# A change to a kernel

A Trainium2 kernel in Tile. Each change is traced through the code before it is run; then its result is given, and at the end why.

## The inputs

From the reference program:

~~~python
D_MODEL = 2048
BATCH = 1
SEQ = 1024
DEPTH = 1
W_A = D_MODEL // 2
DH_A = 128
H_A = W_A // DH_A
D_C = D_MODEL // 8
H_IDX = 16
D_IDX = 64
TOPK_MAX = 256
Q_BLOCK = 128
W_M = D_MODEL - W_A
H_M = 4
DV_M = W_M // H_M
DK_M = DV_M // 2
CONV_W = 4
CHUNK = 64
N_BUCKETS = 32
MAX_DIST = 128
ALPHA = (2 * DEPTH) ** 0.25
BETA = (8 * DEPTH) ** -0.25
LN_EPS = 1e-5
SPLITS = (
    W_A,
    D_C,
    W_A,
    H_IDX * D_IDX,
    D_IDX,
    H_IDX,
    H_M * DK_M,
    H_M * DK_M,
    W_M,
    H_M,
    H_M,
    W_M,
    W_M,
)
N_COLS = sum(SPLITS)
kernel_name = 'hymba_dsa_mlstm_deepnorm'
_drawn_inputs = setup_inputs
def setup_inputs(seed: int = 0) -> dict:
    key = jax.random.key(seed)
    ks = jax.random.split(key, 20)
    f32 = jnp.float32
    nrm = lambda k, s, sc: jax.random.normal(k, s, f32) * sc
    return {
        'x': nrm(ks[0], (BATCH, SEQ, D_MODEL), 1.0),
        'w_in': nrm(ks[1], (DEPTH, D_MODEL, N_COLS), D_MODEL ** -0.5),
        'b_igate': nrm(ks[2], (DEPTH, H_M), 0.1),
        'b_fgate': jnp.linspace(3.0, 6.0, H_M, dtype=f32)[None] + nrm(ks[3], (DEPTH, H_M), 0.1),
        'kv_norm_g': 1.0 + nrm(ks[4], (DEPTH, D_C), 0.02),
        'w_uk': nrm(ks[5], (DEPTH, H_A, DH_A, D_C), D_C ** -0.5),
        'w_uv': nrm(ks[6], (DEPTH, H_A, D_C, DH_A), D_C ** -0.5),
        'idx_k_ln_g': 1.0 + nrm(ks[7], (DEPTH, D_IDX), 0.02),
        'idx_k_ln_b': nrm(ks[8], (DEPTH, D_IDX), 0.02),
        'rel_bias': nrm(ks[9], (N_BUCKETS, H_A), 0.5),
        'conv_w': nrm(ks[10], (DEPTH, CONV_W, 2 * H_M * DK_M), CONV_W ** -0.5),
        'conv_b': nrm(ks[11], (DEPTH, 2 * H_M * DK_M), 0.01),
        'mh_norm_g': 1.0 + nrm(ks[12], (DEPTH, W_M), 0.02),
        'w_out': nrm(ks[13], (DEPTH, W_A + W_M, D_MODEL), BETA * (W_A + W_M) ** -0.5),
        'ln_g': 1.0 + nrm(ks[14], (DEPTH, D_MODEL), 0.02),
        'ln_b': nrm(ks[15], (DEPTH, D_MODEL), 0.02),
    }
def setup_inputs(seed=0):
    import zlib
    import numpy as np
    out = dict(_drawn_inputs(seed))
    spreads = {}
    factors = {'b_igate': 64.0,
     'kv_norm_g': 34.225,
     'idx_k_ln_g': 8.0,
     'idx_k_ln_b': 8.0,
     'rel_bias': 5.226,
     'conv_b': 8.0,
     'mh_norm_g': 147.903,
     'ln_g': 21.59,
     'ln_b': 21.318}
    for name, (base, spread) in spreads.items():
        noise = np.random.default_rng([zlib.crc32(name.encode()), seed]).standard_normal(out[name].shape)
        drawn = base * np.exp(spread * noise) if base else spread * noise
        out[name] = __import__('jax').numpy.asarray(drawn.astype(out[name].dtype))
    for name, factor in factors.items():
        out[name] = (out[name] * factor).astype(out[name].dtype)
    return out
~~~

## The kernel

This version passes the check below. Parts that the changes do not touch are left out, as marked.

~~~python
import math
from contextlib import ExitStack
from types import SimpleNamespace
import numpy as np
import concourse.bass as bass
import concourse.tile as tile
from concourse import mybir
F32 = mybir.dt.float32
F32R = mybir.dt.float32r
BF16 = mybir.dt.bfloat16
I32 = mybir.dt.int32
AF = mybir.ActivationFunctionType
OP = mybir.AluOpType
PSUM = bass.MemoryType.PSUM
DRAM = bass.MemoryType.DRAM
P = 128
T = 1024
D = 2048
KT = D // P
H_A = 8
DH = 128
D_C = 256
H_IDX = 16
D_IDX = 64
TOPK = 256
H_M = 4
DV = 256
# ... lines 28 to 30 left out
N_BUCKETS = 32
# ... lines 32 to 35 left out
O_QA, O_C, O_ZA, O_QI, O_KI, O_WI = 0, 1024, 1280, 2304, 3328, 3392
O_QM, O_KM, O_VM, O_I, O_F, O_OM, O_ZM = 3408, 3920, 4432, 5456, 5460, 5464, 6488
G_QI = 0
G_ZA = 8
G_QA = 16
G_HEAD = 24
NG = 48
M_C, M_KI, M_WI, M_IF, NM = 0, 256, 320, 336, 344
S_LNG, S_LNB, S_BI, S_BF, S_KVG, S_CONV, S_MHG = 0, 1, 2, 3, 4, 6, 46
NS = 54
# ... lines 46 to 52 stand in the diff
AHEAD, LAG = 1, 2
def group_columns():
    cols = np.zeros((NG, P), np.int64)
    r = np.arange(P)
    for j in range(8):
        cols[G_QI + j] = O_QI + j * P + r
        cols[G_ZA + j] = O_ZA + j * P + r
        cols[G_QA + j] = O_QA + j * P + r
    for h in range(H_M):
        g = G_HEAD + 6 * h
        for j in range(2):
            cols[g + 2 + 2 * j] = O_OM + h * DV + j * P + r
            cols[g + 3 + 2 * j] = O_ZM + h * DV + j * P + r
# ... lines 66 to 68 left out
def t5_far_onehot():
    half = N_BUCKETS // 2
# ... lines 71 to 73 left out
    large = half + (np.log(nf / np.float32(half)) / np.float32(math.log(MAX_DIST / half))
                    * np.float32(N_BUCKETS - half)).astype(np.int32)
    bucket = np.where(n < half, n, np.minimum(large, N_BUCKETS - 1))
# ... lines 77 to 80 left out
def kernel_body(ctx, tc, a, out):
    nc = tc.nc
    vec, act, pool, pe, sync = nc.vector, nc.scalar, nc.gpsimd, nc.tensor, nc.sync
    def split(hi, lo, src):
        act.copy(hi, src)
        vec.tensor_tensor(lo, src, hi.bitcast(F32), op=OP.subtract)
    def mm3(ps, ah, al, bh, bl, start, stop):
        pe.matmul(ps, ah, bh, start=start, stop=False)
        pe.matmul(ps, ah, bl, start=False, stop=False)
        return pe.matmul(ps, al, bh, start=False, stop=stop)
    def refine_rsqrt(y, var, t):
        vec.reciprocal(y, t)
        vec.tensor_tensor(t, y, y, op=OP.mult)
        vec.scalar_tensor_tensor(out=t, in0=var, scalar=EPS, in1=t, op0=OP.add, op1=OP.mult)
        vec.tensor_scalar(t, t, -0.5, 1.5, op0=OP.mult, op1=OP.add)
        vec.tensor_tensor(y, y, t, op=OP.mult)
    cp = ctx.enter_context(tc.tile_pool(name="cp", bufs=1))
    dp = ctx.enter_context(tc.tile_pool(name="dp", bufs=1, space=DRAM))
# ... lines 99 to 107 left out
    def urgent():
        return tc.high_priority(offset=W_PRIO)
    one_col = cp.tile([P, 4, 2], F32, name="one_col")
    zero_col = cp.tile([P, 4, 2], F32, name="zero_col")
    vec.memset(zero_col, 0.0)
    vec.memset(one_col, 0.0)
    vec.memset(one_col[:, :, 0:1], 1.0)
    def small(j, p=P):
        return smalls[0:p, j:j + 1]
    gate_a = dp.tile([8, P, T], F32, name="gate_a")
# ... lines 118 to 123 stand in the diff
    bias_d = dp.tile([H_A, NV], F32, name="bias_d")
    vec_d = dp.tile([P, H_A, NV], F32, name="vec_d")
    mask_d = [dp.tile([P, (t + 1) * P], BF16, name=f"mask_d{t}") for t in range(8)]
    def bcast_rows(ap):
        return bass.AP(tensor=ap.tensor, offset=ap.offset, ap=[[0, P]] + list(ap.ap))
    sp = ctx.enter_context(tc.tile_pool(name="sp", bufs=1))
    wp = ctx.enter_context(tc.tile_pool(name="wp", bufs=1))
    def s4(name, shape=(P, T), dt=F32):
        return sp.tile(list(shape), dt, name=name, tag="s4", bufs=S4)
# ... lines 133 to 139 stand in the diff
            split(wh, wl, raw)
        return wh, wl
    ph = ctx.enter_context(ExitStack())
# ... lines 143 to 150 stand in the diff
        raw = s4("xraw")
        n = 2 if k == 0 else 1
# ... lines 153 to 167 stand in the diff
        for k0 in range(0, KT, CK):
            wh, wl = load_w(a["wg"][g, :, k0:k0 + CK, :], W_PRIO)
            for k in range(CK):
# ... lines 171 to 191 stand in the diff
    mi = [s4("mi", (P, min(3, 8 - 3 * i), NM)) for i in range(3)]
# ... lines 193 to 203 stand in the diff
                vec.tensor_copy(narrow(t), ps[:, 0:NM])
            else:
                act.copy(narrow(t), ps[:, 0:NM])
    first = [G_QI, G_ZA]
    whole = {g: pp.tile([P, T], F32, name="pj") for g in first}
    acc = {g: [whole[g][:, s] for s in halves] for g in first}
    tok = [bank("pj0") for _ in range(4)]
    for k0, n in ((0, 1), (1, 3), (4, 4), (8, 4)):
        ws = {}
        for k in range(k0, k0 + n):
            if k == 0:
                ws[G_QI] = load_w(a["wg"][G_QI, :, 0:1, :], 0)
            load_x(k)
            for g in first:
                if g not in ws:
                    ws[g] = load_w(a["wg"][g, :, k0:k0 + n, :], W_PRIO if k0 else 0)
                project(acc[g], ws[g][0][:, k - k0], ws[g][1][:, k - k0], k)
            wm = load_w(a["wm"][k], W_PRIO if k0 else 0)
# ... lines 222 to 226 left out
    for k in range(12, 16):
        wm = load_w(a["wm"][k], W_PRIO)
# ... lines 229 to 232 left out
    for g in first:
        wh, wl = load_w(a["wg"][g, :, 12:16, :], W_PRIO)
        for k in range(12, 16):
            project(acc[g], wh[:, k - 12], wl[:, k - 12], k)
    tok = [bank("pj0") for _ in range(4)]
    for k in range(KT):
        wm = load_w(a["wm"][k], W_PRIO)
        for t in range(4):
            project_narrow(tok[t], t + 4, *wm, k)
    def index_queries(ps):
        qa = s4("qa", (P, T - W0), F32R)
        qb = s4("qb", (P, T - W0), F32R)
        with urgent():
            act.copy(qa[0:64], ps[0:64, W0:T])
            act.copy(qb[64:128], ps[64:128, W0:T])
            vec.tensor_tensor(qa[64:128], ps[0:64, W0:T], qa[0:64].bitcast(F32), op=OP.subtract)
            vec.tensor_tensor(qb[0:64], ps[64:128, W0:T], qb[64:128].bitcast(F32), op=OP.subtract)
        return qa, qb
    q_first = index_queries(whole[G_QI])
    gate_attention(0, whole[G_ZA])
    for t in range(4):
        store_narrow(t + 4, tok[t])
    n = len(marks)
    nxt = group(G_ZA + 1)
# ... lines 257 to 265 left out
    vec.scalar_tensor_tensor(out=tt8, in0=mv8[:, :, 0], scalar=-1.0, in1=rs8, op0=OP.mult, op1=OP.mult)
# ... lines 267 to 273 left out
    with tc.high_priority(offset=I_PRIO), tc.issue_after(marks[n + 7].ins):
# ... lines 275 to 292 left out
    with tc.high_priority(offset=I_PRIO), tc.issue_after(marks[n + 11].ins):
# ... lines 294 to 312 left out
    def gates():
        R4 = (H_M, T)
        def ch(ap):
# ... lines 316 to 320 left out
        vec.tensor_scalar(frow, frow, small(S_BF, H_M), None, op0=OP.add)
        vec.scalar_tensor_tensor(out=neg, in0=frow, scalar=-1.0, in1=frow, op0=OP.mult, op1=OP.min)
# ... lines 323 to 328 left out
        vec.tensor_scalar(w1, e, 1.0, 1.0, op0=OP.add, op1=OP.subtract)
        vec.tensor_tensor(w1, e, w1, op=OP.subtract)
        vec.tensor_tensor(w1, w1, neg, op=OP.mult)
        vec.tensor_tensor(ln, ln, w1, op=OP.add)
        lf = frow
        vec.scalar_tensor_tensor(out=lf, in0=frow, scalar=0.0, in1=ln, op0=OP.min, op1=OP.subtract)
# ... lines 335 to 338 left out
        vec.tensor_tensor_scan(out=b, data0=keep, data1=lf, initial=0.0, op0=OP.mult, op1=OP.add)
        u = ln
        vec.scalar_tensor_tensor(out=u, in0=irow, scalar=small(S_BI, H_M), in1=b,
                                 op0=OP.add, op1=OP.subtract)
# ... lines 343 to 345 left out
        vec.tensor_tensor_scan(out=R, data0=keep, data1=u, initial=0.0, op0=OP.add, op1=OP.max)
# ... lines 347 to 353 left out
        vec.tensor_tensor(dc, mp, rl, op=OP.subtract)
# ... lines 355 to 359 left out
        vec.tensor_tensor(ch(it), mp.unsqueeze(2).broadcast_to([H_M, NCH, L]), ch(R), op=OP.subtract)
# ... lines 361 to 365 left out
        wg = frow
        vec.tensor_tensor(ch(wg), ch(u), rl.unsqueeze(2).broadcast_to([H_M, NCH, L]), op=OP.subtract)
        act.activation(st[32:32 + H_M], wg, AF.Exp)
        vec.tensor_tensor(b, b, R, op=OP.add)
        act.activation(st[64:64 + H_M], b, AF.Exp, scale=-1.0)
        return st
    def gate_columns(st):
        for half in range(2):
            ps = bank("gt")
            for c in range(4):
                cc = half * 4 + c
                pe.transpose(ps[:, c * 96:(c + 1) * 96], st[:, cc * L:(cc + 1) * L], ident[0:96, 0:96])
            vec.tensor_copy(gcol[:, half * 4:half * 4 + 4],
                            ps[:, 0:384].rearrange("p (c k h) -> p c k h", k=3, h=32)[:, :, :, 0:H_M])
# ... lines 380 to 412 left out
    def count(th, op):
        for t in range(2, 8):
            junk = s4("junk", (P, T), BF16)[:, 0:(t + 1) * P]
            vec.tensor_scalar(junk, sc[t], 0.0 if th is None else th[:, t - 2:t - 1], 0.0,
                              op0=op, op1=OP.add, accum_out=cnt[:, t - 2:t - 1])
# ... lines 418 to 422 left out
        vec.scalar_tensor_tensor(out=cand, in0=sel, scalar=1 << bit, in1=sgn,
                                 op0=OP.bitwise_or, op1=OP.bitwise_xor)
        count(cand.bitcast(F32), OP.is_ge)
        vec.tensor_scalar(take, cnt, TOPK - 0.5, float(1 << bit), op0=OP.is_ge, op1=OP.mult)
        vec.tensor_tensor(sel, sel, take, op=OP.bitwise_or)
    need = cp.tile([P, 6], F32, name="need")
    def search_rest():
        vec.tensor_tensor(thr.bitcast(I32), sel, sgn, op=OP.bitwise_xor)
        count(thr, OP.is_gt)
        vec.tensor_scalar(need, cnt, -1.0, float(TOPK), op0=OP.mult, op1=OP.add)
    def select(t):
        if True:
            w = (t + 1) * P
            col = slice(t - 2, t - 1)
# ... lines 437 to 439 left out
            vec.tensor_tensor_scan(out=pre, data0=ones[:, 0:1].broadcast_to([P, w]), data1=eq, initial=0.0,
                                   op0=OP.mult, op1=OP.add)
# ... lines 442 to 446 left out
            vec.tensor_scalar(m, pre, -BIG, BIG, op0=OP.mult, op1=OP.add)
# ... lines 448 to 450 left out
    def search(n):
        for _ in range(n):
            if steps:
                steps.pop(0)()
# ... lines 455 to 457 left out
    sync.dma_start(rb, a["rel_bias"])
    vb = s4("vb", (H_A, NV))
    for i in range(2):
        ps = bank("vb")[0:H_A, 0:NV // 2]
        s = slice(i * NV // 2, (i + 1) * NV // 2)
        pe.matmul(ps, rb, oh[:, s], start=True, stop=True)
        vec.tensor_copy(vb[:, s], ps)
# ... lines 465 to 516 stand in the diff
            for c in range(4):
                pe.transpose(ps[:, c * P:(c + 1) * P], hs[half][:, c, j * P:(j + 1) * P], ident)
            vec.tensor_tensor(sg[:, halves[half]], ps, sg[:, halves[half]], op=OP.mult)
        sync.dma_start(y_d[8 + 2 * h + j], sg)
    def mlstm_half(h, half, n, q, k):
        s = halves[half]
        ri = s4("ri", (P, 2, 512))
        sync.dma_start(ri, bcast_rows(rows_d[h, :, s]))
        pool.affine_select(out=ri[:, 0].rearrange("p (c l) -> p c l", l=L),
                           in_=ri[:, 0].rearrange("p (c l) -> p c l", l=L),
                           compare_op=OP.is_ge, fill=BIG, base=0,
                           pattern=[[0, 4], [1, L]], channel_multiplier=-1)
        pq = s4("pq", (P, 2, 512))
        for c in range(4):
            cs = slice(c * L, (c + 1) * L)
            act.activation(pq[:, 0, cs], ri[:, 0, cs], AF.Exp, scale=-1.0,
                           bias=gcol[:, half * 4 + c, 0, h:h + 1])
        with after(n):
            pt = bank("ktp")
            for c in range(4):
                cs = slice((half * 4 + c) * L, (half * 4 + c + 1) * L)
                pe.transpose(pt[:, c * P:(c + 1) * P], k[:, cs], ident)
            ps = bank("s")
            for c in range(4):
                cs = slice((half * 4 + c) * L, (half * 4 + c + 1) * L)
                pe.matmul(ps[:, c * L:(c + 1) * L], k[:, cs], q[:, cs], start=True, stop=True)
        kw = s4("kw", (P, 4, DK))
        vec.tensor_tensor(kw, pt.rearrange("p (c d) -> p c d", d=DK),
                          gcol[:, half * 4:half * 4 + 4, 1, h:h + 1].broadcast_to([P, 4, DK]),
                          op=OP.mult)
        vec.tensor_tensor(pq[:, 0], ps, pq[:, 0], op=OP.mult)
        vec.tensor_tensor(pq[:, 1], q[:, s], ri[:, 1], op=OP.mult)
        pqh, pql = s4("pqh", (P, 2, 512), F32R), s4("pql", (P, 2, 512), F32R)
        split(pqh, pql, pq)
# ... lines 551 to 583 stand in the diff
                cc = half * 4 + c
                cs = slice(c * L, (c + 1) * L)
                v = vh[:, c], vl[:, c]
                m = n + C_0 + C_D * c
                pn = bank("num")[:, 0:DV + 2]
                with after(m):
                    mm3(pn, pqh[:, 0, cs], pql[:, 0, cs], *v, True, cc == 0)
                    if cc:
                        mm3(pn, pqh[:, 1, cs], pql[:, 1, cs], sh, sl, False, True)
                act.copy(num[:, c], pn[:, 0:DV + 1])
                if cc == NCH - 1:
                    break
                pu = bank("up")[:, 0:DV + 2]
                with after(m):
                    mm3(pu, kws[:, 0, c], kws[:, 1, c], *v, True, True)
                if cc == 0:
                    state = sp.tile([P, DV + 2], F32, name="state")
                    vec.tensor_copy(state, pu)
                else:
                    vec.scalar_tensor_tensor(out=state, in0=state, scalar=dec[:, h, cc:cc + 1], in1=pu,
                                             op0=OP.mult, op1=OP.add)
                sh = sp.tile([P, DV + 2], F32R, name="sh")
                sl = sp.tile([P, DV + 2], F32R, name="sl")
                split(sh, sl, state)
            st = sp.tile([P, 4, 6], F32, name="st6", bufs=2)
            mv = sp.tile([P, 4, 2], F32, name="mv", bufs=2)
            for c in range(4):
                vec.bn_stats(st[:, c], num[:, c, 0:DV])
                vec.bn_aggr(mv[:, c], st[:, c])
            def c4(name):
                return sp.tile([P, 4], F32, name=name, bufs=2)
            den, rd, rs, tt, vv = c4("den"), c4("rd"), c4("rs"), c4("tt"), c4("vv4")
            mean, var = mv[:, :, 0], mv[:, :, 1]
            vec.scalar_tensor_tensor(out=den, in0=num[:, :, DV], scalar=-1.0, in1=num[:, :, DV],
                                     op0=OP.mult, op1=OP.max)
            vec.tensor_tensor(den, den, gcol[:, half * 4:half * 4 + 4, 2, h], op=OP.max)
            vec.reciprocal(rd, den)
            vec.tensor_tensor(vv, rd, rd, op=OP.mult)
            vec.tensor_tensor(vv, vv, var, op=OP.mult)
            act.activation(tt, vv, AF.Sqrt, bias=eps)
            refine_rsqrt(rs, vv, tt)
            vec.tensor_tensor(rs, rs, rd, op=OP.mult)
            vec.scalar_tensor_tensor(out=tt, in0=mean, scalar=-1.0, in1=rs, op0=OP.mult, op1=OP.mult)
            for c in range(4):
# ... lines 628 to 634 stand in the diff
            raw = s4("craw2")
            sync.dma_start(raw, c_d[j])
            ch.append(s4("ch", dt=F32R))
            cl.append(s4("cl", dt=F32R))
            split(ch[j], cl[j], raw)
        return ch, cl
    def keys(h):
        uh, ul = load_w(a["w_uk"][h], A_PRIO)
        if h % 2:
            kh = ap.tile([P, T], F32R, name="kh", bufs=1)
            kl = ap.tile([P, T], F32R, name="kl", bufs=1)
        else:
            kh = s4("kh", dt=F32R)
            kl = s4("kl", dt=F32R)
        for half in range(2):
            s = halves[half]
            ps = bank("kps")
            for c in range(2):
                mm3(ps, uh[:, c], ul[:, c], ch[c][:, s], cl[c][:, s], c == 0, c == 1)
            split(kh[:, s], kl[:, s], ps)
        return kh, kl
    def queries(h):
        raw = s4("qraw")
        sync.dma_start(raw, qa_d[h])
        qh = s4("qh", dt=F32R)
# ... lines 660 to 672 stand in the diff
    HT = T // 2
    yh, yl = {}, {}
    def load_y(q, half, pool_):
        with tc.high_priority(offset=O_PRIO):
            i = half, q
# ... lines 678 to 684 stand in the diff
        ap = ph.enter_context(tc.tile_pool(name="ap", bufs=2))
        def head_inputs(h):
            tb = ap.tile([P, 640], F32, name="tb")
            src = vec_d[:, h]
            sync.dma_start(tb, bass.AP(tensor=src.tensor, offset=src.offset + 127,
                                       ap=[[H_A * NV - 1, P], [1, 640]]))
            gt = ap.tile([P, T], F32, name="gt")
# ... lines 692 to 694 left out
        diagonal = [[ap.tile([P, 512], F32R, name=f"{n}{i}", bufs=1) for n in ("dh", "dl")] for i in range(2)]
# ... lines 696 to 700 left out
        for t in range(8):
            w = max((t + 1) * P, 256)
            m = ap.tile([P, w], BF16, name=f"mask{t}", bufs=1)
# ... lines 704 to 709 left out
            mask.append(m)
        def values(hp):
            uh, ul = load_w(a["w_uv"][hp], A_PRIO)
            vh, vl = [], []
            for b2 in range(4):
                ps = bank("vps", (P, 2, 256))
                for b in range(2):
                    s = slice((2 * b2 + b) * P, (2 * b2 + b + 1) * P)
                    for c in range(2):
                        mm3(ps[:, b], ch[c][:, s], cl[c][:, s], uh[:, c], ul[:, c], c == 0, c == 1)
                vh.append(ap.tile([P, 2, 256], F32R, name=f"vh{b2}", bufs=1))
                vl.append(ap.tile([P, 2, 256], F32R, name=f"vl{b2}", bufs=1))
                split(vh[b2], vl[b2], ps)
            return vh, vl
        def weights(p, qk, tb):
            kh, kl, qh, ql = qk
            pr = []
            for t in (2 * p, 2 * p + 1):
                w = max((t + 1) * P, 256)
                n = 1 if w <= 512 else 2
                ws = w // n
                lg = ap.tile([P, T], F32, name="lg", bufs=6)
                nm = ap.tile([P, 512], F32, name="nm", bufs=3)
                off = 384 if t == 0 else 512 - ws
                pool.tensor_tensor(nm[:, 0:ws], mask[t][:, w - ws:w], tb[:, off:off + ws], op=OP.add)
                mn = ap.tile([P, n], F32, name="mn", bufs=6)
                for i in range(n):
                    s = slice(i * ws, (i + 1) * ws)
                    ps = lp.tile([P, 512], F32, name="lps")[:, 0:ws]
                    qs = slice(t * P, (t + 1) * P)
                    last_logit[0] = mm3(ps, qh[:, qs], ql[:, qs], kh[:, s], kl[:, s], True, True)
                    vec.tensor_tensor_reduce(
                        out=lg[:, s], in0=ps, in1=nm[:, 0:ws] if i == n - 1 else mask[t][:, s],
                        scale=1.0, scalar=mn[:, 0:1] if i else 3e38, op0=OP.add, op1=OP.min,
                        accum_out=mn[:, i:i + 1])
                sm = ap.tile([P, 2], F32, name="sm", bufs=6)
                act.activation(lg[:, 0:w], lg[:, 0:w], AF.Exp, scale=-1.0, bias=mn[:, n - 1:n],
                               accum_out=sm[:, 0:1])
                vec.reciprocal(sm[:, 1:2], sm[:, 0:1])
                (pool if t >= 4 else vec).tensor_scalar(lg[:, 0:w], lg[:, 0:w], sm[:, 1:2], 0.0,
                                                        op0=OP.mult, op1=OP.add)
                pr.append(lg)
            return pr
        def turn(b):
            ps = bank("tps")
            if b.kk == b.p and b.p:
                first = 1
                b.th, b.tl = diagonal[b.p % 2]
            else:
                first = 0
# ... lines 760 to 766 left out
        def mix(b):
            vh, vl = values_of[b.h // 2]
# ... lines 769 to 786 left out
        def consume(n):
            while len(units) > n:
                h, p, pr, gt, end = units.pop(0)
# ... lines 790 to 795 left out
        for h in range(H_A):
# ... lines 797 to 800 left out
            if h + 1 < H_A:
                k_next, q_next = keys(h + 1), queries(h + 1)
            order = range(4) if h < H_A - 1 else range(3, -1, -1)
            for n, p in enumerate(order):
                pr = weights(p, qk, tb)
                consume(AHEAD - 1)
                if n == 0 and h % 2 == 0:
                    while blocks:
                        mix(blocks.pop(0))
                    values_of[h // 2] = values(h // 2)
                units.append((h, p, pr, gt, n == 3))
        consume(0)
        while blocks:
            mix(blocks.pop(0))
        for q in range(4, 8):
            load_y(q, 0, op)
    oq = ctx.enter_context(tc.tile_pool(name="oq", bufs=1))
    ln = []
    for half in range(2):
        z = []
        for t in range(4):
            r0 = half * HT + t * P
            z.append([s4("z") for _ in range(2)])
            for i in range(2):
                (pool if half else sync).dma_start(z[t][i], a["x"][r0:r0 + P, i * T:(i + 1) * T])
        def product(ps, t, kt, wh, wl, n):
            ts = slice(t * P, (t + 1) * P)
            return mm3(ps, yh[half, kt // 2][:, kt % 2, ts], yl[half, kt // 2][:, kt % 2, ts], wh, wl,
                       n == 0, n == KT - 1)
        def residual(t, cb, ps):
            zc = z[t][cb // 2][:, (cb % 2) * 512:(cb % 2) * 512 + 512]
            vec.scalar_tensor_tensor(out=zc, in0=zc, scalar=ALPHA, in1=ps, op0=OP.mult, op1=OP.add)
            vec.bn_stats(st[t][:, cb], zc)
        def norm(t):
            mv = oq.tile([P, 2], F32, name="mv", bufs=2)
            vec.bn_aggr(mv, st[t])
            rs = oq.tile([P, 1], F32, name="rs", bufs=2)
            tt = oq.tile([P, 1], F32, name="tt", bufs=2)
# ... lines 839 to 841 left out
            r0 = half * HT + t * P
            for cb in (3, 0, 1, 2):
                zc = z[t][cb // 2][:, (cb % 2) * 512:(cb % 2) * 512 + 512]
                cs = slice((cb % 2) * 512, (cb % 2) * 512 + 512)
                g, b = ln[cb // 2][:, cs], ln[2 + cb // 2][:, cs]
                if cb == 3:
                    act.mul(nmean, mv[:, 0:1], -1.0)
                    act.activation(zc, zc, AF.Identity, bias=nmean)
                    pool.tensor_tensor(zc, zc, g, op=OP.mult)
                    act.mul(zc, zc, rs)
                    pool.tensor_tensor(zc, zc, b, op=OP.add)
                else:
                    vec.scalar_tensor_tensor(out=zc, in0=zc, scalar=mv[:, 0:1], in1=g, op0=OP.subtract, op1=OP.mult)
                    vec.scalar_tensor_tensor(out=zc, in0=zc, scalar=rs, in1=b, op0=OP.mult, op1=OP.add)
                sync.dma_start(out[r0:r0 + P, cb * 512:(cb + 1) * 512], zc)
        st = [oq.tile([P, 4, 6], F32, name="st", bufs=6) for _ in range(4)]
        order = list(range(8, 16)) + list(range(8))
        def load_wo(cb, kt):
# ... lines 860 to 866 stand in the diff
                split(wh, wl, raw)
            return wh, wl
        for cb in range(4):
            last = half == 1 and cb == 3
            if last:
                ws = [load_wo(cb, kt) for kt in order]
                for t in range(4):
                    ps = (lp.tile([P, 512], F32, name="lps") if t % 2 else bank("zps"))
                    for n, kt in enumerate(order):
                        product(ps, t, kt, *ws[n], n)
# ... lines 877 to 879 left out
            ps = [bank("zps") if cb % 2 else lp.tile([P, 512], F32, name="lps") for _ in range(4)]
            early = [load_wo(cb, kt) for kt in order] if half == 0 and cb == 3 else []
            for n, kt in enumerate(order):
                wh, wl = early[n] if early else load_wo(cb, kt)
                if half == 0 and cb == 0 and 4 <= n < 8:
                    load_y(n - 4, 0, oq)
                with tc.issue_after(last_logit[0].ins):
                    for t in range(4):
                        product(ps[t], t, kt, wh, wl, n)
                if half == 0 and cb == 3 and n % 2:
                    load_y(order[n] // 2, 1, op if n < 8 else oq)
            for t in range(4):
                residual(t, cb, ps[t])
            if not ln:
                for nm in ("ln_g", "ln_b"):
                    for i in range(2):
                        ln.append(s4(nm))
# ... lines 897 to 900 left out
def layout(inputs):
# ... lines 902 to 904 left out
    a["xT"] = np.ascontiguousarray(x.T).reshape(KT, P, T)
    a["x"] = np.ascontiguousarray(x)
    cols = group_columns()
    w = f["w_in"][0]
    wg = w[:, cols.reshape(-1)].reshape(KT, P, NG, P)
    a["wg"] = np.ascontiguousarray(wg.transpose(2, 1, 0, 3))
    small = np.concatenate([O_C + np.arange(D_C), O_KI + np.arange(D_IDX), O_WI + np.arange(H_IDX),
# ... lines 912 to 918 stand in the diff
    s[:4, S_BI] = f["b_igate"][0]
    s[:4, S_BF] = f["b_fgate"][0]
    s[:, S_KVG:S_KVG + 2] = f["kv_norm_g"][0].reshape(2, P).T
    cw, cb = f["conv_w"][0], f["conv_b"][0]
    for j in range(8):
        s[:, S_CONV + 5 * j:S_CONV + 5 * j + 4] = cw[:, j * P:(j + 1) * P].T
        s[:, S_CONV + 5 * j + 4] = cb[j * P:(j + 1) * P]
    s[:, S_MHG:S_MHG + 8] = f["mh_norm_g"][0].reshape(8, P).T
# ... lines 927 to 929 left out
    a["w_uk"] = np.ascontiguousarray(f["w_uk"][0].transpose(0, 2, 1).reshape(H_A, 2, P, DH).transpose(0, 2, 1, 3))
    a["w_uv"] = np.ascontiguousarray(f["w_uv"][0].reshape(4, 2, 2, P, DH).transpose(0, 3, 2, 1, 4))
    wo = f["w_out"][0].reshape(KT, P, 4, 512)
# ... lines 933 to 936 left out
def kernel(**inputs):
# ... lines 938 to 941 left out
    aps = {k: nc.dram_tensor(k, v.shape, mybir.dt.from_np(v.dtype), kind="ExternalInput").ap()
           for k, v in arrays.items()}
    out = nc.dram_tensor("out", (T, D), F32, kind="ExternalOutput").ap()
    with tile.TileContext(nc) as tc, ExitStack() as ctx:
        kernel_body(ctx, tc, aps, out)
    r = run_bass_kernel_spmd(nc, [arrays], core_ids=[0])
    return r.results[0]["out"].reshape(1, T, D)
~~~

## The check

Each version is built for the chip and then run in the instruction-level simulator with its race detector on. The run must end, and the outputs must be finite and agree with the reference within bounds. A version can fail by a data race, a semaphore race, a deadlock, NaN or inf, wrong values, a read of memory that it has not written, or a refusal by the build. The simulator fills memory that was never written with NaN and refuses most reads of bytes that still belong to an earlier tile. Tile gives a tile its slot at its first write; tiles of one tag take their slots in the order in which the code first writes them, while other ready work may be reordered; a deadlock over slots is found when the kernel is built.

## Change 1, to the kernel above

~~~diff
--- before.py
+++ after.py
@@ -46,7 +46,8 @@
 W0 = 256
 NV = 768
 CK = 4
-S4, WB, TB = 13, 3, 3
+NU = 19
+S4, WB, WR, TB = 12, 3, 8, 3
 W_PRIO, A_PRIO, I_PRIO, O_PRIO = 3000, 1500, 100, 200
 K_LAG, K_D = 3, 3
 C_0, C_D = 3, 3
@@ -118,6 +119,8 @@
     qa_d = dp.tile([8, P, T], F32, name="qa_d")
     c_d = dp.tile([2, P, T], F32, name="c_d")
     y_d = dp.tile([KT, P, T], F32, name="y_d")
+    v_d = dp.tile([2, 2, P, 4, 512], F32, name="v_d")
+    part_d = dp.tile([NU, P, 2, T], F32, name="part_d")
     if_d = dp.tile([2 * H_M, T], F32, name="if_d")
     rows_d = dp.tile([H_M, 2, T], F32, name="rows_d")
     decay_d = dp.tile([H_M, NCH], F32, name="decay_d")
@@ -133,7 +136,7 @@
     def load_w(src, prio):
         sh = list(src.shape)
         with tc.high_priority(offset=prio):
-            raw = wp.tile(sh, F32, name="wraw", tag="wraw", bufs=WB + 1)
+            raw = wp.tile(sh, F32, name="wraw", tag="wraw", bufs=WR)
             sync.dma_start(raw, src)
             wh = wp.tile(sh, F32R, name="wh", tag="wh", bufs=WB)
             wl = wp.tile(sh, F32R, name="wl", tag="wl", bufs=WB)
@@ -143,8 +146,13 @@
     xp = ph.enter_context(tc.tile_pool(name="xp", bufs=1))
     ss = ctx.enter_context(tc.tile_pool(name="ss", bufs=4, space=PSUM))
     pp = ph.enter_context(tc.tile_pool(name="pp", bufs=2, space=PSUM))
-    xh = [xp.tile([P, T], F32R, name=f"xh{k}") for k in range(KT)]
-    xl = [xp.tile([P, T], F32R, name=f"xl{k}") for k in range(KT)]
+    def x_tile(name, shape=(P, 4, 512), dt=F32R):
+        return xp.tile(list(shape), dt, name=name, tag="xs", bufs=16)
+    xb = {(q, i): (x_tile("xh"), x_tile("xl")) for q in range(4) for i in range(2)}
+    def xh(k, i):
+        return xb[k // 4, i][0][:, k % 4]
+    def xl(k, i):
+        return xb[k // 4, i][1][:, k % 4]
     def bank(name, shape=(P, 512)):
         return ss.tile(list(shape), F32, name=name, tag="b")
     def load_x(k):
@@ -153,15 +161,16 @@
         for i in range(n):
             s = slice(i * T // n, (i + 1) * T // n)
             sync.dma_start(raw[:, s], a["xT"][k][:, s])
-            split(xh[k][:, s], xl[k][:, s], raw[:, s])
+        for i, s in enumerate(halves):
+            split(xh(k, i), xl(k, i), raw[:, s])
     halves = [slice(0, 512), slice(512, 1024)]
     def project(ps, wh, wl, k):
-        for i, s in enumerate(halves):
-            pe.matmul(ps[i], wh, xh[k][:, s], start=k == 0, stop=False)
-        for i, s in enumerate(halves):
-            pe.matmul(ps[i], wh, xl[k][:, s], start=False, stop=False)
-        for i, s in enumerate(halves):
-            last_mm[0] = pe.matmul(ps[i], wl, xh[k][:, s], start=False, stop=k == KT - 1)
+        for i in range(2):
+            pe.matmul(ps[i], wh, xh(k, i), start=k == 0, stop=False)
+        for i in range(2):
+            pe.matmul(ps[i], wh, xl(k, i), start=False, stop=False)
+        for i in range(2):
+            last_mm[0] = pe.matmul(ps[i], wl, xh(k, i), start=False, stop=k == KT - 1)
     last_mm, marks = [None], []
     def group(g):
         ps = pp.tile([P, T], F32, name="pj")
@@ -171,21 +180,23 @@
                 project([ps[:, s] for s in halves], wh[:, k], wl[:, k], k0 + k)
                 marks.append(last_mm[0])
         return ps
-    def group_tokens(h, half):
-        ps = pp.tile([P, 4, DV], F32, name="pj")
-        for k0 in range(0, KT, 2):
-            wh, wl = load_w(a["wv"][h, :, k0:k0 + 2, :], W_PRIO)
-            for k in range(k0, k0 + 2):
-                for t in range(4):
-                    ts = slice(half * 512 + t * P, half * 512 + (t + 1) * P)
-                    pe.matmul(ps[:, t], xh[k][:, ts], wh[:, k - k0], start=k == 0 and t % 2 == 0, stop=False)
-                    pe.matmul(ps[:, t], xh[k][:, ts], wl[:, k - k0], start=False, stop=False)
-                    last_mm[0] = pe.matmul(ps[:, t], xl[k][:, ts], wh[:, k - k0], start=False,
-                                           stop=k == KT - 1 and t % 2 == 1)
-                marks.append(last_mm[0])
-        return ps
-    def gate_attention(j, ps):
-        z = s4("z")
+    def group_tokens(hp, half, order):
+        ps = [pp.tile([P, 2, 512], F32, name="pj") for _ in range(2)]
+        for n, k in enumerate(order):
+            wh, wl = load_w(a["wv"][hp, :, k, :], W_PRIO)
+            for t in range(4):
+                ts = slice(t * P, (t + 1) * P)
+                last_mm[0] = mm3(ps[t // 2][:, t % 2], xh(k, half)[:, ts], xl(k, half)[:, ts], wh, wl,
+                                 n == 0, n == KT - 1)
+            marks.append(last_mm[0])
+        for u in range(2):
+            v = s4("v", (P, 2, 512))
+            with urgent():
+                act.copy(v[:, 0], ps[u][:, 0])
+                vec.tensor_copy(v[:, 1], ps[u][:, 1])
+            sync.dma_start(v_d[hp, half, :, 2 * u:2 * u + 2, :], v)
+    def gate_attention(j, ps, z=None):
+        z = s4("z") if z is None else z
         with urgent():
             act.activation(z, ps, AF.Silu)
         sync.dma_start(gate_a[j], z)
@@ -193,11 +204,9 @@
     def narrow(t, j0=0, j1=NM):
         return mi[t // 3][:, t % 3, j0:j1]
     def project_narrow(ps, t, wh, wl, k):
-        ts = slice(t * P, (t + 1) * P)
+        ts = slice(t % 4 * P, (t % 4 + 1) * P)
         ps = ps[:, 0:NM]
-        pe.matmul(ps, xh[k][:, ts], wh, start=k == 0, stop=False)
-        pe.matmul(ps, xh[k][:, ts], wl, start=False, stop=False)
-        last_mm[0] = pe.matmul(ps, xl[k][:, ts], wh, start=False, stop=k == KT - 1)
+        last_mm[0] = mm3(ps, xh(k, t // 4)[:, ts], xl(k, t // 4)[:, ts], wh, wl, k == 0, k == KT - 1)
     def store_narrow(t, ps):
         with urgent():
             if t % 2:
@@ -465,52 +474,207 @@
     sync.dma_start(bias_d[:], vb)
     sync.dma_start(vec_d[:], bcast_rows(bias_d[:]))
     q = q_first
+    natural, late_first = list(range(KT)), list(range(8, KT)) + list(range(8))
     for j in range(8):
         n = len(marks)
-        nxt = group(G_QI + j + 1 if j < 7 else G_ZA + 2)
+        if j < 7:
+            nxt = group(G_QI + j + 1)
+        else:
+            group_tokens(0, 0, natural)
         with tc.high_priority(offset=I_PRIO), tc.issue_after(marks[n + 3].ins):
             for i in range(2):
                 index_head(2 * j + i, q[i])
         if j < 7:
             q = index_queries(nxt)
-    for j in range(2, 8):
-        gate_attention(j, nxt if j == 2 else group(G_ZA + j))
-        search(3)
-    for j in range(8):
-        ps = group(G_QA + j)
-        q = s4("q")
-        with urgent():
-            act.mul(q, ps, -DH ** -0.5)
-        sync.dma_start(qa_d[j], q)
-        search(3)
+    search(3)
+    group_tokens(0, 1, natural)
+    search(5)
     gate_rows = gates()
+    group_tokens(1, 0, natural)
+    with tc.issue_after(last_mm[0].ins):
+        gate_columns(gate_rows)
+    search(5)
+    group_tokens(1, 1, late_first)
+    search(4)
+    def x_sums(raw_a, raw_b, eng):
+        u, w = s4("u", (P, 2, 512)), s4("w", (P, 2, 512))
+        top, bot = halves
+        eng.tensor_tensor(u[:, 0], raw_a[:, bot], raw_b[:, bot], op=OP.add)
+        eng.tensor_tensor(u[:, 1], u[:, 0], raw_a[:, top], op=OP.subtract)
+        eng.tensor_tensor(w[:, 0], raw_a[:, top], raw_a[:, bot], op=OP.subtract)
+        eng.tensor_tensor(w[:, 1], raw_b[:, top], u[:, 1], op=OP.subtract)
+        return u[:, 0], u[:, 1], w[:, 0], w[:, 1]
+    def x_raw(k):
+        raw = s4("xraw")
+        sync.dma_start(raw, a["xT"][k])
+        return raw
+    def x_forms_first():
+        X = {"a11": xb[0, 0], "a12": xb[1, 0], "a22": xb[1, 1]}
+        names = ("s1", "s2", "s3", "s4")
+        for n in names:
+            X[n] = (x_tile("xh"), x_tile("xl"))
+        for k in range(4):
+            for n, src in zip(names, x_sums(x_raw(k), x_raw(4 + k), pool)):
+                split(X[n][0][:, k], X[n][1][:, k], src)
+        return X
+    def x_forms_second():
+        raws = [x_raw(8 + k) for k in range(8)]
+        top, bot = halves
+        X = {}
+        def form(name, srcs):
+            X[name] = (x_tile("xh"), x_tile("xl"))
+            for k in range(4):
+                split(X[name][0][:, k], X[name][1][:, k], srcs[k])
+        def sums(f0, f1, op, out=None):
+            out = out or [t[:, i] for t in (s4("u", (P, 2, 512)), s4("u", (P, 2, 512))) for i in range(2)]
+            for o, i0, i1 in zip(out, f0, f1):
+                pool.tensor_tensor(o, i0, i1, op=op)
+            return out
+        a11, a21 = [[r[:, s] for r in raws[0:4]] for s in halves]
+        a12, a22 = [[r[:, s] for r in raws[4:8]] for s in halves]
+        form("a11", a11)
+        form("a12", a12)
+        s1 = sums(a21, a22, OP.add)
+        form("s1", s1)
+        s2 = sums(s1, a11, OP.subtract, s1)
+        form("s2", s2)
+        form("s4", sums(a12, s2, OP.subtract, a12))
+        form("s3", sums(a11, a21, OP.subtract, a11))
+        form("a22", a22)
+        return X
+    class Unit:
+        def __init__(self, i, g, second, X):
+            self.i, self.g, self.second, self.X = i, g, second, X
+            self.raw = {}
+            self.res = x_tile("res", (P, 2, T), F32)
+            if second:
+                with urgent():
+                    sync.dma_start(self.res, part_d[i])
+            self.ps = None
+        def block(self, q, n):
+            if (q, n) not in self.raw:
+                r = wp.tile([P, 4, P], F32, name="wraw", tag="wraw", bufs=WR)
+                k0 = 4 * (q + 2 * self.second)
+                sync.dma_start(r, a["wg"][self.g + n, :, k0:k0 + 4, :])
+                self.raw[q, n] = r
+            return self.raw[q, n]
+        def weights(self, name):
+            with urgent():
+                b11, b21 = self.block(0, 0), self.block(1, 0)
+                if name in ("b11", "b21"):
+                    src, eng = (b11, vec) if name == "b11" else (b21, vec)
+                else:
+                    b12 = self.block(0, 1)
+                    if name == "t1":
+                        src, eng = wp.tile([P, 4, P], F32, name="wraw", tag="wraw", bufs=WR), vec
+                        pool.tensor_tensor(src, b12, b11, op=OP.subtract)
+                    else:
+                        b22 = self.block(1, 1)
+                        if name == "t2":
+                            pool.tensor_tensor(b12, b22, b12, op=OP.subtract)
+                            pool.tensor_tensor(b11, b12, b11, op=OP.add)
+                            src, eng = b11, vec
+                        elif name == "b22":
+                            src, eng = b22, vec
+                        elif name == "t3":
+                            src, eng = b12, pool
+                        else:
+                            pool.tensor_tensor(b21, b21, b11, op=OP.subtract)
+                            src, eng = b21, pool
+                wh = wp.tile([P, 4, P], F32R, name="wh", tag="wh", bufs=WB)
+                wl = wp.tile([P, 4, P], F32R, name="wl", tag="wl", bufs=WB)
+                act.copy(wh, src)
+                eng.tensor_tensor(wl, src, wh.bitcast(F32), op=OP.subtract)
+            return wh, wl
+        def product(self, ps, wname, xname, start):
+            wh, wl = self.weights(wname)
+            fh, fl = self.X[xname]
+            for k in range(4):
+                for n, (w, x) in enumerate(((wh, fh), (wh, fl), (wl, fh))):
+                    last_mm[0] = pe.matmul(ps, w[:, k], x[:, k], start=start and k == 0 and n == 0,
+                                           stop=k == 3 and n == 2, skip_group_check=True)
+                if k % 2:
+                    marks.append(last_mm[0])
+        def add(self, dst, ps, first):
+            with urgent():
+                if first and not self.second:
+                    act.copy(dst, ps)
+                else:
+                    vec.tensor_tensor(dst, ps, dst, op=OP.add)
+        def begin(self):
+            self.ps = pp.tile([P, 2, 512], F32, name="pj")
+            self.product(self.ps[:, 0], "b11", "a11", True)
+            self.add(self.res[:, 0, 0:512], self.ps[:, 0], True)
+        def middle(self):
+            r, pa, pc = self.res, self.ps[:, 0], self.ps[:, 1]
+            pb = bank("pb")
+            self.product(pb, "b21", "a12", True)
+            self.add(r[:, 0, 0:512], pb, False)
+            self.product(pc, "t1", "s1", True)
+            self.add(r[:, 1, 512:], pc, True)
+            self.product(pa, "t2", "s2", False)
+            self.add(r[:, 1, 0:512], pa, True)
+            self.product(pc, "b22", "s4", False)
+            self.add(r[:, 1, 0:512], pc, False)
+            self.product(pa, "t3", "s3", False)
+            self.add(r[:, 1, 512:], pa, False)
+        def end(self):
+            self.product(self.ps[:, 0], "t4", "a22", False)
+            self.add(self.res[:, 0, 512:], self.ps[:, 0], True)
+            if not self.second:
+                sync.dma_start(part_d[self.i], self.res)
+    heads = [[G_HEAD + 6 * h + 2 * j for j in range(3)] for h in range(H_M)]
+    others = [G_ZA + j for j in (2, 4, 6)] + [G_QA + j for j in (0, 2, 4, 6)]
+    sequence = []
+    for h in range(H_M):
+        sequence += [heads[h][0]] + others[2 * h:2 * h + 2] + heads[h][1:]
+    assert len(sequence) == NU
+    begun = {}
+    def unit(i, second, X):
+        for j in (i, i + 1):
+            if j == i + 1:
+                begun[i].middle()
+            if j < NU and j not in begun:
+                begun[j] = Unit(j, sequence[j], second, X)
+                begun[j].begin()
+        u = begun.pop(i)
+        u.end()
+        return u.res
+    X = x_forms_first()
+    for i in range(NU):
+        unit(i, False, X)
+        search(2)
+    X = x_forms_second()
     def after(n):
         ctx = ExitStack()
         ctx.enter_context(tc.high_priority(offset=I_PRIO))
-        ctx.enter_context(tc.issue_after(marks[n].ins))
+        ctx.enter_context(tc.issue_after(marks[min(n, len(marks) - 1)].ins))
         return ctx
     def conv(ps, col, name):
         x0 = s4(name)
-        with urgent():
+        with tc.high_priority(offset=I_PRIO):
             act.activation(x0, ps, AF.Identity, bias=small(col + 4), scale=small(col + 3))
             for d in range(1, 4):
                 vec.scalar_tensor_tensor(out=x0[:, d:], in0=ps[:, 0:T - d], scalar=small(col + 3 - d),
                                          in1=x0[:, d:], op0=OP.mult, op1=OP.add)
         act.activation(x0, x0, AF.Silu)
         return x0
-    def mlstm_gate(h, j):
-        g = G_HEAD + 6 * h + 2 + 2 * j
-        parts = []
-        for i, fn in enumerate((AF.Sigmoid, AF.Silu)):
-            r = s4("sg")
-            ps = group(g + i)
-            with urgent():
-                act.activation(r, ps, fn)
-            parts.append(r)
-        sg, sz = parts
-        vec.scalar_tensor_tensor(out=sg, in0=sg, scalar=small(S_MHG + 2 * h + j), in1=sz,
+    def mlstm_gate(h, j, r):
+        with tc.high_priority(offset=I_PRIO):
+            for i, fn in enumerate((AF.Sigmoid, AF.Silu)):
+                act.activation(r[:, i], r[:, i], fn)
+        sg = s4("sg")
+        vec.scalar_tensor_tensor(out=sg, in0=r[:, 0], scalar=small(S_MHG + 2 * h + j), in1=r[:, 1],
                                  op0=OP.mult, op1=OP.mult)
         return sg
+    def other(g, r):
+        for i in range(2):
+            if g < G_QA:
+                gate_attention(g - G_ZA + i, r[:, i], r[:, i])
+            else:
+                with tc.high_priority(offset=I_PRIO):
+                    act.mul(r[:, i], r[:, i], -DH ** -0.5)
+                sync.dma_start(qa_d[g - G_QA + i], r[:, i])
     def mlstm_store(h, j, hs, sg):
         for half in range(2):
             ps = bank("ht")
@@ -551,33 +715,37 @@
         kws = s4("kws", (P, 2, 4, DK), F32R)
         split(kws[:, 0], kws[:, 1], kw)
         return pqh, pql, kws
-    def split_values(ps):
+    def split_values(h, half):
+        raw = s4("vraw", (P, 4, DV))
+        sync.dma_start(raw, v_d[h // 2, half, :, :, h % 2 * DV:(h % 2 + 1) * DV])
         vh, vl = s4("vh", (P, 4, DV + 2), F32R), s4("vl", (P, 4, DV + 2), F32R)
-        with urgent():
-            split(vh[:, :, 0:DV], vl[:, :, 0:DV], ps)
+        split(vh[:, :, 0:DV], vl[:, :, 0:DV], raw)
         vec.tensor_copy(vh[:, :, DV:DV + 2], one_col)
         vec.tensor_copy(vl[:, :, DV:DV + 2], zero_col)
         return vh, vl
     def mlstm(h):
-        g = G_HEAD + 6 * h
-        q = conv(group(g), S_CONV + 5 * h, "q")
-        k = conv(group(g + 1), S_CONV + 5 * (H_M + h), "k")
+        i = 5 * h
+        r = unit(i, True, X)
+        q = conv(r[:, 0], S_CONV + 5 * h, "q")
+        k = conv(r[:, 1], S_CONV + 5 * (H_M + h), "k")
         vec.tensor_scalar(k, k, DK ** -0.5, None, op0=OP.mult)
-        if h == 0:
-            with tc.issue_after(last_mm[0].ins):
-                gate_columns(gate_rows)
-        n = len(marks)
-        ps = group_tokens(h, 0)
-        parts = [mlstm_half(h, half, n + K_LAG + K_D * half, q, k) for half in range(2)]
+        if h:
+            stores(h - 1)
+        more = others[2 * h:2 * h + 2]
+        i += 1
+        for n, g in enumerate(more):
+            m = len(marks)
+            r = unit(i + n, True, X)
+            if n == len(more) - 1:
+                parts = [mlstm_half(h, half, m + K_LAG + K_D * half, q, k) for half in range(2)]
+            other(g, r)
+        i += len(more)
         state = None
-        hs = []
+        hs, gates_ = [], []
         for half in range(2):
-            vh, vl = split_values(ps)
+            vh, vl = split_values(h, half)
             n = len(marks)
-            if half == 0:
-                ps = group_tokens(h, 1)
-            else:
-                gate = mlstm_gate(h, 0)
+            gates_.append(mlstm_gate(h, half, unit(i + half, True, X)))
             pqh, pql, kws = parts[half]
             num = s4("num", (P, 4, DV + 1))
             for c in range(4):
@@ -628,7 +796,7 @@
                 vec.tensor_scalar(num[:, c, 0:DV], num[:, c, 0:DV], rs[:, c:c + 1], tt[:, c:c + 1],
                                   op0=OP.mult, op1=OP.add)
             hs.append(num)
-        return hs, gate
+        return hs, gates_
     def latent():
         ch, cl = [], []
         for j in range(2):
@@ -660,13 +828,16 @@
         ql = s4("ql", dt=F32R)
         split(qh, ql, raw)
         return qh, ql
+    done = {}
+    def stores(h):
+        hs, gates_ = done.pop(h)
+        for j in range(2):
+            mlstm_store(h, j, hs, gates_[j])
     for h in range(H_M):
-        hs, gate = mlstm(h)
-        if h == H_M - 1:
-            ch, cl = latent()
-            k_next, q_next = keys(0), queries(0)
-        mlstm_store(h, 0, hs, gate)
-        mlstm_store(h, 1, hs, mlstm_gate(h, 1))
+        done[h] = mlstm(h)
+    ch, cl = latent()
+    k_next, q_next = keys(0), queries(0)
+    stores(H_M - 1)
     ph.close()
     lp = ctx.enter_context(tc.tile_pool(name="lp", bufs=4, space=PSUM))
     op = ctx.enter_context(tc.tile_pool(name="op", bufs=1))
@@ -678,7 +849,7 @@
             yh[i] = pool_.tile([P, 2, HT], F32R, name=f"yh{q}")
             yl[i] = pool_.tile([P, 2, HT], F32R, name=f"yl{q}")
             for k in range(2):
-                raw = wp.tile([P, HT], F32, name="wraw", tag="wraw", bufs=WB + 1)
+                raw = wp.tile([P, HT], F32, name="wraw", tag="wraw", bufs=WR)
                 sync.dma_start(raw, y_d[2 * q + k, :, half * HT:(half + 1) * HT])
                 split(yh[i][:, k], yl[i][:, k], raw)
     with ExitStack() as ph:
@@ -860,7 +1031,7 @@
             if half == 0 and cb == 0:
                 return load_w(a["wo"][cb, :, kt], O_PRIO)
             with tc.high_priority(offset=O_PRIO):
-                raw = wp.tile([P, 512], F32, name="wraw", tag="wraw", bufs=WB + 1)
+                raw = wp.tile([P, 512], F32, name="wraw", tag="wraw", bufs=WR)
                 sync.dma_start(raw, a["wo"][cb, :, kt])
                 wh = oq.tile([P, 512], F32R, name=f"woh{kt}")
                 wl = oq.tile([P, 512], F32R, name=f"wol{kt}")
@@ -912,7 +1083,7 @@
                             O_I + np.arange(H_M), O_F + np.arange(H_M)])
     a["wm"] = np.ascontiguousarray(w[:, small]).reshape(KT, P, NM)
     a["wv"] = np.ascontiguousarray(
-        w[:, O_VM:O_VM + H_M * DV].reshape(KT, P, H_M, DV).transpose(2, 1, 0, 3))
+        w[:, O_VM:O_VM + H_M * DV].reshape(KT, P, 2, 2 * DV).transpose(2, 1, 0, 3))
     s = np.zeros((P, NS), np.float32)
     s[:, S_LNG] = np.tile(f["idx_k_ln_g"][0], 2)
     s[:, S_LNB] = np.tile(f["idx_k_ln_b"][0], 2)
~~~

### Trace

1. Hunks in order.
 - Constants: S4 13→12, WR=8 for tag `wraw`, NU=19.
 - DRAM tiles `v_d` and `part_d`.
 - X storage becomes 16 slots of tag `xs`, (P,4,512), reached by `xh(k,i)`/`xl(k,i)`. `load_x`, `project` and `project_narrow` follow.
 - `group_tokens` uses two `pj` tiles, 512 columns per matmul, and writes `v_d`.
 - The order of searches, `gates()` and `gate_columns` changes. `x_sums`, `x_forms_*` and `Unit` are added.
 - `mlstm`, `mlstm_gate` and `split_values` are rewritten, `other` and `stores` are added, `load_y`/`load_wo` take WR, and `layout` reshapes `wv`.

2. X storage. Slot size is 4·512·4 = 8192 B, and 16 of them make 131072 B, equal to the old 32·4096. `load_x(0)` writes `xb[0,0]` and `xb[0,1]`; k=4 starts `xb[1,*]`; k=15 ends `xb[3,*]`, index 15%4=3. `project_narrow` with t=5 reads `xh(k,1)` at (5%4)·128 = 128, which is token 640. Correct.

3. `group_tokens`. Each `ps[t//2][:, t%2]` is one 2 KiB bank with its own start at n==0 and stop at n==15, so no group clears another's bits (the Trainium skill's PSUM page: `first_mm` clears the whole bank). `wv` is [2,P,16,512], so `a["wv"][hp,:,k,:]` is [P,512]. The store covers t=2u..2u+1, and the read for h=3 takes `v_d[1,half,:,:,256:512]`. Each byte is written before `split_values` reads it.

4. Is the seven-product scheme right? Tokens give i and K-blocks q, so a21=`xb[0,1]`. `x_sums` gives S1=a21+a22, S2=S1−a11, S3=a11−a21, S4=a12−S2, in the order of `names`.
 Weights: t1=b12−b11. At t2, b12 becomes b22−b12 = T3 and b11 becomes T3+b11 = T2. t4 is b21−T2 = −T4.
 Results:
 - `res[:,0,0:512]` = P1+P2.
 - `res[:,1,512:]` = P5, then +(P1+P6+P7).
 - `res[:,1,0:512]` = (P1+P6) + (P5+P3).
 - `res[:,0,512:]` = P1+P6+P7−P4.
 All four match the standard identities.

5. Do overwritten raws hurt? b12 is read by t1 before t2 rewrites it, b11's product is in `begin`, and b21's product precedes t4. Tile orders these write-after-read pairs.

6. PSUM restart. `product(pa,"t2","s2",False)` follows a product with stop=True. The PSUM page says the last flag has no effect and the bits stay set, so it adds. pa and pc are different banks. `add` reads between groups are ordered by dependency. Two `pj` tiles, four banks, plus four `b` banks make eight.

7. Second pass. `k0 = 4*(q+2)` picks K tiles 8..15, matching `x_raw(8+k)`. In `x_forms_second`, S2 overwrites S1 after `form("s1")`; `a12` is overwritten after `form("a12")`; `a11` is overwritten after its form and after S2. a22 is never touched. `res` starts from `part_d[i]` and every quarter is only added to. Unit 0 to 18 all stored `part_d`.

8. Indices. The sequence lengths are 5+5+5+4 = 19. For h=3: i=15 is the head, 16 the last of `others` (QA+6), and 17 and 18 are the gates. `others` covers ZA 2..7 and QA 0..7; ZA 0 comes from `first` and ZA 1 from the earlier `nxt`.

9. `xs` slots. The first pass keeps 6 (a11,a12,a22) + 8 forms = 14, plus 2 `res`. Freed before: `xb[2,*]`, `xb[3,*]` (8), then `xb[0,1]` (2). `late_first` reads k 8..15 first, so the order of release fits. In the second pass 14+2 again; `res(i+1)` needs `res(i-1)`, whose readers come earlier in code.

10. `wraw`. Five tiles per unit plus two of the next is 7, and b12' is the 8th. t1' needs the slot of one of unit i's tiles, all last read by `end(i)`, which precedes `middle(i+1)`. No cycle.

11. `s4` at 12 in `mlstm`. After both `mlstm_half` calls at most q, k, 3+3 results and ri, pq, kw = 11. Half 0: 6+vh+vl+vraw+sg = 10, then num 11. Half 1's `vl` may want a 13th, but `parts[0]` and the old vh/vl are freed by matmuls gated on marks of the earlier unit only.

12. Tail: hs 2, gates 2, ch/cl 4, kh/kl 2, qraw, qh = 12, and `ql` is the 13th while `stores(H_M-1)` stands later in code. Is it a deadlock? `mlstm_store` first-writes no `s4` tile. Its PSUM tiles come after `kps`, which do not need `ql`. That ready work can go ahead and free num and sg, so it closes.

13. `gates()` now runs after 8 search steps, while the score tiles are live. Its allocations and those of `sc` are left out, so a slot cycle cannot be shown. `x_forms_second` needs 8 raws + 2 = 10 of 12, after calls for 17+38 = 55 search steps.

14. Space. Tag `s4` is sized by vh, 4·258·4 = 4128 B. Before: 131072+53664+20480 = 205216. After: 131072+49536+28672 = 209280, a rise of 4064. State/sh/sl add 3096, ident 512, gcol 384, smalls 216 and other visible small tiles about 630, giving about 214.1 KB against the nominal 212992 (208 KiB). The old version on the same count is 210056, with under 3,000 B left for the left-out tiles that are open beside `xp`. The dtype, place and size of those, and the scratch size at the left-out builder line, are not printed. The total is therefore not settled; this is the main risk.

15. Engine legality. Pool operands are SBUF only (`x_sums`, t1..t4, `sums`). PSUM is read by vec/act. F32R halves are written by copy or subtract as in `split`. `marks[min(n, len-1)]` guards n+12 in unit 18, which adds 12 marks.

16. Precision. Index queries still use `project`, and the keys `project_narrow` with the same products, so the top-k choice is unaffected. Only smooth paths go through the sums in fp32 with split products, so the added rounding is small.

17. Weighing. No printed line gives a fault; the algebra, slots and indices close. The riskiest new access is the accumulation onto pa after its read, closed by the bits staying set and by Tile's ordering. Refusal for space and a slot cycle around `gates()` remain possible. The forecast is a pass, with moderate confidence.

Verdict before the run: it passes the check (chance of passing: 63 in 100).

### Result

The version was refused by the build.

~~~text
ValueError: Not enough space for pool "xp" with 128 kb per partition, max_allocated=0 in MemoryType.SB. There was 124.8125 kb per partition left
  Pool allocated at kernel.py:146
  line 1116, in kernel: with tile.TileContext(nc) as tc, ExitStack() as ctx:
~~~

## Trying a fix

Step 14 found this fault. The message's pool "xp" wants 128 kb with 124.8125 kb left, which is 3264 B short. `WR` = 8 against the old `WB + 1` = 4 adds 8192 B, and one `s4` slot fewer returns only 4128 B. Two fewer `wraw` slots free 4096 B.

~~~diff
--- before.py
+++ after.py
@@ -48,5 +48,5 @@
 CK = 4
 NU = 19
-S4, WB, WR, TB = 12, 3, 8, 3
+S4, WB, WR, TB = 12, 3, 6, 3
 W_PRIO, A_PRIO, I_PRIO, O_PRIO = 3000, 1500, 100, 200
 K_LAG, K_D = 3, 3
~~~

The pools before `xp` shrink by 4096 B against the 3264 B missing, so 832 B remain. In code order at most four `wraw` tiles are live: `b11`, `b21`, `b12` with `t1` or `b22`, then two units' first pairs. Six slots therefore close no cycle. The refusal hid everything later: `ql` as the thirteenth `s4` tile, the left-out `s4` uses around `gates()`, and the values of the product scheme. A pass is more likely than not. Chance of passing: 70 in 100.

The patched version passed the check.

The run confirms that the pool now fits and that six `wraw` slots close no cycle; the left-out `s4` uses and the product values also pass the check. The patched version was not run on a chip. The patch cures the fault, since the memory is no longer requested. It gives up two slots of early raw-weight loads, while six still exceed the old four. Dropping more `s4` slots is another place, not tested here.

## Why change 1 failed

The deciding rule comes from the message: a pool must fit in what the pools already open leave. `xp` itself did not grow, since sixteen slots of 8192 B equal the old thirty-two tiles of 4096 B.

Before the change, `WB + 1` slots of `wraw` and thirteen `s4` slots together kept the open pools 4064 B smaller, and `xp` fitted with 800 B over. Seven slots would free 2048 B and would still be refused (not run).

On a chip. The build refuses this version, so no program exists and nothing reaches a chip.

The trace in hindsight. Step 14 named the risk but did not conclude that there was a fault, so the fix section says too much with "found". Its rise of 4064 B is right, but it then set visible tiles of "about 214.1 KB against the nominal 212992 (208 KiB)". That already exceeds the limit by about 1.1 thousand bytes, and left-out tiles could only add to it. The step nevertheless called the total "not settled". Step 17 then wrote that "No printed line gives a fault", which is false of the line that sets `WR` to 8, and forecast a pass.

It also left the old version under 3,000 B before the other tiles. That is less than the growth, so the comparison alone pointed to a refusal.

The assumption left unchecked was that some scratch setting might enlarge the limit. The SBUF page of the Trainium skill gives about 208 KiB usable, and nothing printed suggested more.

Step 10 counted up to eight `wraw` tiles. That is how many early loads could fill, not how many are needed, and the patched version builds with six. Its finding of no cycle held. So did step 12's, as the patched version keeps `S4` at 12, and the risk of step 13 around `gates()` did not materialise.

To carry over. When a change raises the `bufs` of a tag in a kernel that nearly fills SBUF, compare the net growth in bytes with the most that the old kernel can have had free. If the slots of the printed tiles in pools that are open together already exceed the usable size, forecast a refusal, since unseen tiles only add.
